# A change to a kernel

A Trainium2 kernel in Tile. Each change is traced through the code before it is run; then its result is given, and at the end why.

## The inputs

From the reference program:

~~~python
D_MODEL = 1024
BATCH = 1
SEQ = 1024
DEPTH = 2
DEC_BATCH = 8
DEC_SEQ = 16
PAST_LEN = 128
CHUNK = 64
N_MIXERS = 2
N_A_LAYERS = (DEPTH + 1) // 2
N_B_LAYERS = DEPTH // 2
CONV_WIDTH = 4
EPS = 1e-6
D_RNN = D_MODEL
LRU_BLOCKS = 4
LRU_BLOCK_W = D_RNN // LRU_BLOCKS
LRU_C = 8.0
SSD_EXPAND = 2
D_INNER = SSD_EXPAND * D_MODEL
SSD_HEAD_DIM = 64
SSD_HEADS = D_INNER // SSD_HEAD_DIM
SSD_GROUPS = 4
SSD_HPG = SSD_HEADS // SSD_GROUPS
SSD_STATE = 128
SSD_GN = SSD_GROUPS * SSD_STATE
SSD_CONV_DIM = D_INNER + 2 * SSD_GN
SSD_IN_DIM = D_INNER + SSD_CONV_DIM + SSD_HEADS
D_FF = -(-8 * D_MODEL // (3 * 256)) * 256
kernel_name = 'hybrid_rglru_ssd_stream_step'
~~~

The reference program's inputs, by name, type and shape:

~~~text
x_prompt: float32 [1, 1024, 1024]
x_sample: float32 [8, 16, 1024]
state_lru_conv: float32 [1, 8, 3, 1024]
state_lru_h: float32 [1, 8, 1024]
state_ssd_conv: float32 [1, 8, 3, 3072]
state_ssd: float32 [1, 8, 32, 64, 128]
norm_mix_pre: float32 [2, 1024]
norm_mix_post: float32 [2, 1024]
norm_ffn_pre: float32 [2, 1024]
norm_ffn_post: float32 [2, 1024]
lru_w_in: float32 [1, 1024, 2048]
lru_conv_w: float32 [1, 4, 1024]
lru_conv_b: float32 [1, 1024]
lru_w_r: float32 [1, 4, 256, 256]
lru_b_r: float32 [1, 4, 256]
lru_w_i: float32 [1, 4, 256, 256]
lru_b_i: float32 [1, 4, 256]
lru_lambda: float32 [1, 1024]
lru_w_out: float32 [1, 1024, 1024]
ssd_w_in: float32 [1, 1024, 5152]
ssd_conv_w: float32 [1, 4, 3072]
ssd_conv_b: float32 [1, 3072]
ssd_dt_bias: float32 [1, 32]
ssd_a_log: float32 [1, 32]
ssd_d: float32 [1, 32]
ssd_norm: float32 [1, 2048]
ssd_w_out: float32 [1, 2048, 1024]
ffn_w_gate: float32 [2, 1024, 2816]
ffn_w_up: float32 [2, 1024, 2816]
ffn_w_down: float32 [2, 2816, 1024]
~~~

## The kernel

This version passes the check below. Parts that the changes do not touch are left out, as marked.

~~~python
from contextlib import ExitStack
import numpy as np
import concourse.bass as bass
import concourse.tile as tile
from concourse import bass_utils, mybir
from concourse._compat import with_exitstack
F32 = mybir.dt.float32
F32R = mybir.dt.float32r
I32 = mybir.dt.int32
AF = mybir.ActivationFunctionType
ALU = mybir.AluOpType
P = 128
D = 1024
KD = 8
SEQ, NS, LS = 1024, 8, 16
T = SEQ + NS * LS
TB, NTB = 384, 3
QB = 288
TH = T // 2
NQ = SEQ + NS * (LS + 3)
NPAD = NQ + 3
QC = NQ // 3
SQ0 = SEQ + 3
RW = 1180
DFF = 2816
NFF = DFF // P
NF0 = 4
CHUNKS = [[0]] + [[2 * c + 1, 2 * c + 2] for c in range(5)]
DIN = 2048
NG, HPG, HD, NST = 4, 8, 64, 128
NH = NG * HPG
NT = T // P
NC = SEQ // P
EPS = 1e-6
TAIL = (0, 0, 2)
RATE = 0.4
SSD_ORDER = [(x[0], int(x[1])) for x in "x0 x1 x2 z0 x3 z1 z2 z3".split()]
MUL, ADD, SUB, MIN, MAX = ALU.mult, ALU.add, ALU.subtract, ALU.min, ALU.max
LRU_UNITS = ("rec.0 rec.1 rec.2 rec.3 gate.0 rec.4 rec.5 gate.1 rec.6 rec.7 gate.2 gbr.0 gbr.1 gate.3 "
# ... lines 40 to 43 left out
    def ffn(l):
        r = [(n, l, f) for f in (0, 1, 2, 3, 0, 1, *range(4, NFF)) for n in ("fg", "fu")]
        return r + [("fd", l, b, h) for bs in CHUNKS for h in range(2) for b in bs]
# ... lines 47 to 54 left out
    def mt(a, c0):
        return a[:, c0:c0 + P].reshape(KD, P, P).transpose(1, 0, 2).reshape(P, 1024)
# ... lines 57 to 90 left out
PV = {}
# ... lines 92 to 96 left out
NPV = _o
LRU0, SSD0, DT0 = PV["lcw"][0], PV["scw"][0], PV["dtb"][0]
NPK = LRU0 + max(SSD0 - LRU0, DT0 - SSD0)
CS = {}
# ... lines 101 to 104 left out
NCS = _o
def fm(v):
    n = v.shape[0] // P
    return v.reshape(n, P, *v.shape[1:]).swapaxes(0, 1).reshape(P, -1)
def lay_inputs(w):
    w = {k: np.asarray(v) for k, v in w.items()}
    x = np.concatenate([w["x_prompt"].reshape(SEQ, D), w["x_sample"].reshape(NS * LS, D)], axis=0)
    xt = np.ascontiguousarray(x.T).reshape(KD, P, T).transpose(1, 0, 2)
    wu = np.stack([lay_unit(d, w) for d in plan()])
    pv = np.zeros((P, NPV), np.float32)
    def put(n, a):
        pv[:, PV[n][0]:PV[n][1]] = a
# ... lines 117 to 131 left out
    same = i[:, None] // LS == i[None, :] // LS
    up = i[:, None] <= i[None, :]
    cs = np.concatenate([np.eye(P), up, up & same, np.ones((P, 1)),
                         i[:, None] // LS == np.arange(NS)[None, :]], axis=1).astype(np.float32)
    scs = fm(w["state_ssd_conv"][0].transpose(2, 0, 1)).reshape(P, 24, 24).transpose(1, 0, 2)
    lcs = w["state_lru_conv"][0].transpose(2, 0, 1).reshape(KD, P, 24)
    s0 = w["state_ssd"][0].reshape(NS, NG, HPG * HD, NST).transpose(1, 0, 3, 2)
    return {k: np.ascontiguousarray(v) for k, v in
            dict(xt=xt, wu=wu, pv=pv, cs=cs, lcs=lcs, scs=scs, s0=s0).items()}
IN_SHAPES = dict(xt=(P, KD, T), wu=(len(plan()), P, 1024), pv=(P, NPV), cs=(P, NCS), lcs=(KD, P, 24), scs=(24, P, 24),
                 s0=(NG, NS, P, 512))
OUT_SHAPES = dict(yt=(P, KD, T), lco=(KD, P, 27), lho=(KD, P, 9), sco=(24, P, 27), sp=(NG, P, 512),
                  ss=(NG, NS, P, 512))
def lay_outputs(r):
    y = r["yt"].transpose(1, 0, 2).reshape(D, T).T
    lco = r["lco"].reshape(D, 9, 3).transpose(1, 2, 0)
    lho = r["lho"].reshape(D, 9).T
    sco = r["sco"].reshape(3072, 9, 3).transpose(1, 2, 0)
    sp = r["sp"].transpose(0, 2, 1).reshape(1, 1, NH, HD, NST)
    ss = r["ss"].transpose(1, 0, 3, 2).reshape(1, NS, NH, HD, NST)
    c = np.ascontiguousarray
    return (c(y[:SEQ].reshape(1, SEQ, D)), c(y[SEQ:].reshape(NS, LS, D)),
            c(lco[None, :1]), c(lho[None, :1]), c(sco[None, :1]), c(sp),
            c(lco[None, 1:]), c(lho[None, 1:]), c(sco[None, 1:]), c(ss))
def seg(tb):
    return tb * TB, TB if tb < 2 else SEQ - 2 * TB
class Op:
    __slots__ = ("engine", "name", "args", "kw", "reads", "writes", "cost", "ins", "after")
def cols(a):
    n = 1
    for _, m in a.ap[1:]:
        n *= m
    return n
# ... lines 165 to 186 left out
class Recorder:
    ENGINES = ("tensor", "vector", "scalar", "gpsimd", "sync")
    def __init__(self, nc):
        self.nc, self.ops = nc, []
        for e in self.ENGINES:
            setattr(self, e, Recorder.Engine(self, e))
    class Engine:
        def __init__(self, rec, engine):
            self.rec, self.engine = rec, engine
        def __getattr__(self, name):
            def call(*args, **kw):
                return self.rec.add(self.engine, name, args, kw)
            return call
    def add(self, engine, name, args, kw):
        op = Op()
        op.engine, op.name, op.args, op.kw, op.after, op.ins = engine, name, args, kw, [], None
        aps = [("out", a) if j == 0 else ("in", a) for j, a in enumerate(args)] + list(kw.items())
        aps = [(k, a) for k, a in aps if hasattr(a, "tensor") and hasattr(a, "ap")]
        op.writes = [(a.tensor.name, box(a)) for k, a in aps if k == "out"]
# ... lines 206 to 223 left out
    def latest_starts(self, slots):
# ... lines 225 to 227 left out
        def hit(b, c):
            return all(x0 < y1 and y0 < x1 for (x0, x1), (y0, y1) in zip(b, c))
        first, users = {}, {}
        for j, op in enumerate(ops):
            pre = set()
            for n, b in op.reads:
# ... lines 234 to 250 left out
        for tag, (names, bufs) in slots.items():
# ... lines 252 to 256 left out
        t, pe = 0.0, {}
        for j, op in enumerate(ops):
            if op.engine == "tensor":
                pe[j] = t
# ... lines 261 to 269 left out
    def emit(self, tc, slots):
        late, first = self.latest_starts(slots)
        rank = sorted(range(len(late)), key=late.__getitem__)
        prio = [0] * len(late)
        for r, j in enumerate(rank):
            prio[j] = r
        info = mybir.DependencyInfo(mybir.DependencyClass.NoSync, mybir.DependencyReason.DATA)
        gate = {}
        for names, _ in slots.values():
            names = sorted(names, key=first.get)
            gate.update({b: a for a, b in zip(names, names[1:])})
        for j, op in enumerate(self.ops):
            with tc.high_priority(tc.tile_snap_priority() - prio[j]):
                op.ins = getattr(getattr(self.nc, op.engine), op.name)(*op.args, **op.kw).ins
            for n, _ in op.writes:
                if n in gate:
                    tc.add_manual_dep(op.ins, self.ops[first[gate[n]]].ins.name, info, reason="slot order")
            for o in op.after:
                tc.add_manual_dep(op.ins, o.ins.name, info, reason="issue order")
def inside(c, b):
    return all(y0 <= x0 and x1 <= y1 for (x0, x1), (y0, y1) in zip(c, b))
class Block:
    n = TB
    def __init__(self, t, s="hl"):
        self.t = [t.row(F32R, s) for _ in range(5)] + [t.get(t.tp, "last", TB, F32R, s, 3)]
    def part(self, k, lo):
        i = k + 8 * lo
        return self.t[i // 3][:, i % 3 * TB:(i % 3 + 1) * TB]
    def pieces(self, k):
        return [(slice(0, TB), self.part(k, 0), self.part(k, 1))]
class Quarters:
    n = QB
    def __init__(self, tiles, b):
        self.tiles, self.b = tiles, b
    def part(self, k, lo):
        return self.tiles[self.b, k // 4, lo][:, k % 4 * QB:(k % 4 + 1) * QB]
class Across:
    def __init__(self, t, tiles, tb):
        self.cuts = []
        a, end = tb * TB, (tb + 1) * TB
        while a < end:
            b = a // QB
            e = min(end, (b + 1) * QB)
            self.cuts.append((Quarters(tiles, b), slice(a - tb * TB, e - tb * TB), slice(a - b * QB, e - b * QB)))
            for half in range(2):
                for lo in range(2):
                    if (b, half, lo) not in tiles:
                        tiles[b, half, lo] = t.row(F32R, "hq")
            a = e
    def pieces(self, k):
        return [(src, q.part(k, 0)[:, dst], q.part(k, 1)[:, dst]) for q, src, dst in self.cuts]
class Trunk:
    def __init__(self, ctx, tc, i, o):
        self.tc, self.nc, self.i, self.o = tc, Recorder(tc.nc), i, o
        self.cp = ctx.enter_context(tc.tile_pool(name="cp", bufs=1))
        self.wp = ctx.enter_context(tc.tile_pool(name="wp", bufs=8))
        self.rp = ctx.enter_context(tc.tile_pool(name="rp", bufs=32))
        self.tp = ctx.enter_context(tc.tile_pool(name="tp", bufs=6))
        self.sm = ctx.enter_context(tc.tile_pool(name="sm", bufs=2))
        self.pm = ctx.enter_context(tc.tile_pool(name="pm", bufs=4, space=bass.MemoryType.PSUM))
        self.px = ctx.enter_context(tc.tile_pool(name="px", bufs=4, space=bass.MemoryType.PSUM))
        self.dr = ctx.enter_context(tc.tile_pool(name="dr", bufs=1, space=bass.MemoryType.DRAM))
# ... lines 332 to 343 left out
        self.slots = {}
    def nm(self, s):
        self.uid += 1
        return f"{s}_{self.uid}"
    def get(self, pool, tag, n, dt, s, bufs=None):
        t = pool.tile([P, n], dt, tag=tag, name=self.nm(s), bufs=bufs)
        self.slots.setdefault(tag, ([], bufs or pool.bufs))[0].append(t.tensor.name)
        return t
    def row(self, dt=F32, s="row"):
        return self.get(self.rp, "row", RW, dt, s)
    def tmp(self, n=TB, dt=F32, s="tmp"):
        return self.get(self.tp, "tmp", n, dt, s, 3)
    def ntmp(self, tag):
        return self.get(self.tp, tag, TB, F32, tag, {"npost": 3, "npre": 2}[tag])
    def psm(self):
        return self.get(self.pm, "mm", 512, F32, "mm")
    def psx(self, tag="aux"):
        return self.get(self.px, tag, 512, F32, tag, {"aux": 3, "one": 1}[tag])
    def half(self, tag, dt):
        return self.get(self.wp, tag, 512, dt, tag, 4 if tag == "wr" else 8)
    def fill(self):
        while self.n_raw < len(self.entries):
# ... lines 366 to 369 left out
            for a in range(n):
                for h in range(2):
                    r = self.half("wr", F32)
                    self.nc.sync.dma_start(r, self.i["wu"][u + a][:, h * 512:(h + 1) * 512])
                    t.append(r)
            self.raws[self.n_raw] = t
            self.raw_out += 2 * n
            self.n_raw += 1
    def split_w(self, r):
        nc = self.nc
        h, l = self.half("wh", F32R), self.half("wl", F32R)
        nc.scalar.copy(h, r)
        nc.vector.tensor_tensor(out=l, in0=r, in1=h.bitcast(F32), op=SUB)
        return h, l
    def pump(self):
# ... lines 385 to 387 left out
        G = self.nc.gpsimd
# ... lines 389 to 413 left out
    def take(self, *want, ahead=True):
        assert self.units[self.n_take] == want, (self.units[self.n_take], want)
        u = self.n_take
        n = 7 if want[0] == "fg" and want[2] >= NF0 else 2
        self.n_take += 2 if n == 7 else 1
        while len(self.preps.get(u, ())) < n:
            self.pump()
        if ahead and n == 2:
            while self.n_entry < len(self.entries) and self.entries[self.n_entry][0] <= self.n_take:
                self.pump()
        return self.preps.pop(u)
    def mm3(self, ps, wh, wl, rh, rl, first, last):
        mm = self.nc.tensor.matmul
        o = mm(ps, wh, rh, start=first, stop=False)
        self.n_mm += 3
        for g in [g for g in self.gates if g[0] <= self.n_mm]:
            o.after.append(g[1])
            self.gates.remove(g)
        mm(ps, wh, rl, start=False, stop=False)
        mm(ps, wl, rh, start=False, stop=last)
    def gemm(self, w, act):
        ps = self.psm()
        if id(act) in self.norms:
            sums, bc = self.norms.pop(id(act))
            self.gates += [(self.n_mm + 27, sums), (self.n_mm + 51, bc)]
        for k in range(KD):
            (wh, wl), c = w[k // 4], slice(k % 4 * P, (k % 4 + 1) * P)
            self.mm3(ps[:, :act.n], wh[:, c], wl[:, c], act.part(k, 0), act.part(k, 1), k == 0, k == KD - 1)
        return ps
    def split_k(self, pieces, src, scale=None, k=0):
        nc = self.nc
        for c, h, l in pieces:
            a = src[:, c]
            if scale is None:
                nc.scalar.copy(h, a)
                o = nc.vector.tensor_tensor(out=l, in0=a, in1=h.bitcast(F32), op=SUB)
            else:
                g = self.pv("g", scale * 8 + k)
                nc.scalar.activation(h, a, AF.Copy, scale=g)
                o = nc.vector.scalar_tensor_tensor(out=l, in0=a, scalar=g, in1=h.bitcast(F32), op0=MUL, op1=SUB)
        return o
    def split(self, srcs, scale=None, root=None):
        hl = Block(self)
        for k in range(KD):
            o = self.split_k(hl.pieces(k), srcs[k], scale, k)
            if k > 1 and root is not None:
                o.after.append(root)
        return hl
    def sumsq(self, srcs, tag, tail=0):
        nc = self.nc
        n = len(srcs) - tail
        def sq(out, a):
            nc.scalar.activation(out, a, AF.Square)
        s = self.ntmp(tag)
        sq(s, srcs[0])
        for j, a in enumerate(srcs[1:], 1):
            if j == n:
                yield s
# ... lines 472 to 479 left out
    def rstd_bc(self, parts, n, tag, tail=0):
        nc = self.nc
        V = nc.vector
        pt = self.psx("one" if tag == "npre" else "aux")
        pb, ps = pt[:, :TB], pt[:, TB:TB + 3]
        mm = []
        for j, s in enumerate(parts):
            for c in range(3):
                mm.append(nc.tensor.matmul(ps[:, c:c + 1], s[:, c * P:(c + 1) * P], self.ones,
# ... lines 489 to 495 left out
        for _ in range(3):
# ... lines 497 to 504 left out
    def load_x(self, tb, src):
        ts = []
        for k in range(0, KD, 3):
            n = min(3, KD - k)
            r = self.row(s="x")
            self.nc.sync.dma_start(r[:, :n * TB].rearrange("p (k t) -> p k t", k=n),
                                   src[:, k:k + n, tb * TB:(tb + 1) * TB])
            ts.append(r)
        return ts
    def xk(self, xt, k):
        return xt[k // 3][:, k % 3 * TB:(k % 3 + 1) * TB]
    def store_x(self, tb, k, xt, dst):
        if k % 3 == 2 or k == KD - 1:
            n = k % 3 + 1
            self.nc.sync.dma_start(dst[:, k + 1 - n:k + 1, tb * TB:(tb + 1) * TB],
                                   xt[k // 3][:, :n * TB].rearrange("p (k t) -> p k t", k=n))
    def pre_sum(self, xt):
        return list(self.sumsq([self.xk(xt, k) for k in range(KD)], "npre"))
    def pre_rstd(self, tb, s, tail=0):
        if tb == 0:
            self.rs_next = self.row(s="rstd")
        pb = self.rstd_bc(s, D, "npre", tail)
        self.nc.scalar.copy(self.rs_next[:, tb * TB:(tb + 1) * TB], pb)
    def first_rstd(self, tb, xt):
        xk = [self.xk(xt[tb], k) for k in range(KD)]
        self.pre_rstd(tb, list(self.sumsq(xk[:4], "npost")) + list(self.sumsq(xk[4:], "npre")), 1)
    def boundary(self, tb, rows, xin, gpost, gpre, xout, quarters=None):
        nc = self.nc
        V = nc.vector
        c = slice(tb * TB, (tb + 1) * TB)
        xt = self.load_x(tb, xin)
        pb = self.rstd_bc(self.sumsq([r[:, c] for r in rows], "npost", TAIL[tb]), D, "npost",
                          TAIL[tb])
        self.gates.append((self.n_mm + 33, self.norm[0]))
# ... lines 539 to 549 left out
        for k in range(KD):
            r, x = rows[k][:, c], self.xk(xt, k)
            order.append(V.scalar_tensor_tensor(out=r, in0=r, scalar=self.pv("g", gpost * 8 + k), in1=pb,
                                                op0=MUL, op1=MUL))
# ... lines 554 to 571 left out
    def in_order(self, ops):
        for a, b in zip(ops, ops[1:]):
            b.after.append(a)
    def scaled(self, out, ps, tb, lo=0, hi=TB):
        self.times_rs(out, ps[:, lo:hi], tb * TB + lo, hi - lo)
    def times_rs(self, out, i, t0, n):
        r = self.rs[:i.shape[0], t0:t0 + n]
        if len(out.shape) == 3:
            i, r = (a.rearrange("p (b s) -> p b s", s=LS) for a in (i, r))
        self.nc.vector.tensor_tensor(out=out, in0=i, in1=r, op=MUL)
    def pv(self, n, j, w=1):
        a = PV[n][0] + j
        if a >= SSD0:
            a -= SSD0 - LRU0
        return self.pvt[:, a:a + w]
    def cst(self, n):
        return self.cs[:, CS[n][0]:CS[n][1]]
    def evac_pad(self, ps, row, tb):
        nc = self.nc
        c0, n = seg(tb)
        self.scaled(row[:, 3 + c0:3 + c0 + n], ps, tb, 0, n)
        if tb == 2:
            v = row[:, SQ0:SQ0 + 152].rearrange("p (b s) -> p b s", s=19)
            self.scaled(v[:, :, 3:19], ps, tb, n, TB)
    def pad_row(self, src):
        nc = self.nc
        state = self.get(self.sm, "cst", 24, F32, "cst", 3)
        nc.sync.dma_start(state, src)
        row = self.row(s="pad")
        v = row[:, SQ0:SQ0 + 152].rearrange("p (b s) -> p b s", s=19)
        nc.gpsimd.memset(row[:, 0:3], 0.0)
        nc.gpsimd.tensor_copy(v[:, :, 0:3], state.rearrange("p (b s) -> p b s", s=3))
        return row
    def conv(self, row, out, cw, cb, state):
        nc = self.nc
        cso = self.get(self.sm, "cso", 27, F32, "cso", 2)
        v = row[:, SQ0:SQ0 + 152].rearrange("p (b s) -> p b s", s=19)
        nc.gpsimd.tensor_copy(cso[:, 0:3], row[:, SEQ:SEQ + 3])
        nc.gpsimd.tensor_copy(cso[:, 3:27].rearrange("p (b s) -> p b s", s=3), v[:, :, 16:19])
        nc.sync.dma_start(state, cso)
        nc.scalar.activation(out[:, :NQ], row[:, :NQ], AF.Identity, bias=cb, scale=cw[:, 0:1])
        for k in range(1, 4):
            nc.vector.scalar_tensor_tensor(out=out[:, :NQ], in0=row[:, k:k + NQ], scalar=cw[:, k:k + 1],
                                           in1=out[:, :NQ], op0=MUL, op1=ADD)
    def softplus(self, out, x, t1, t2, t3):
        nc = self.nc
        V = nc.vector
# ... lines 619 to 630 left out
    def lru(self, hn, xt):
        nc = self.nc
        V, A, G = nc.vector, nc.scalar, nc.gpsimd
        lt = self.lt
        nlam, spos, sneg = lt[:, 0:8], lt[:, 8:16], lt[:, 16:24]
        V.tensor_scalar(out=nlam, in0=self.pv("lam", 0, 8), scalar1=-1.0, scalar2=None, op0=MUL)
        t = self.tmp(24, s="lt")
        self.softplus(spos, nlam, t[:, 0:8], t[:, 8:16], t[:, 16:24])
        V.tensor_scalar(out=spos, in0=spos, scalar1=8.0, scalar2=None, op0=MUL)
        V.tensor_scalar(out=sneg, in0=spos, scalar1=-1.0, scalar2=None, op0=MUL)
        recs, xcs, xch, xcl, held = {}, {}, {}, {}, []
        def rec_tb(w, m, tb, ps=None):
            if m not in recs:
                recs[m] = self.pad_row(self.i["lcs"][m])
            ps = ps if ps is not None else self.gemm(w, hn[tb])
            self.evac_pad(ps, recs[m], tb)
            if tb == 2:
                if m in (3, 5, 7):
                    held.append(m)
                else:
                    conv(m)
        def conv(m):
            xcs[m] = self.row(s="xc")
            self.conv(recs.pop(m), xcs[m], self.pv("lcw", m * 4, 4), self.pv("lcb", m), self.o["lco"][m])
        def gate_split(k):
            for m in (2 * k, 2 * k + 1):
                xch[m], xcl[m] = self.row(F32R, "xch"), self.row(F32R, "xcl")
                A.copy(xch[m][:, :NQ], xcs[m][:, :NQ])
                V.tensor_tensor(out=xcl[m][:, :NQ], in0=xcs[m][:, :NQ], in1=xch[m][:, :NQ].bitcast(F32), op=SUB)
        def gate(w, k):
# ... lines 661 to 663 left out
            order = []
            for j, m in enumerate(ms):
                r[m], i[m] = self.row(s="r"), self.row(s="i")
                for dst, o, b in ((r[m], 0, "lbr"), (i[m], 256, "lbi")):
# ... lines 668 to 685 left out
            for m in ms:
# ... lines 687 to 697 left out
                G.tensor_copy(lho[:, 1:9], vx[:, :, 15])
                nc.sync.dma_start(self.o["lho"][m], lho)
            self.in_order(order)
        def gbr_tb(w, m, tb):
            ps = self.gemm(w, hn[tb])
            t = self.tmp(s="gelu")
            self.scaled(t, ps, tb)
            A.activation(t, t, AF.Gelu_apprx_tanh)
            c0, n = seg(tb)
            x = xcs[m]
            V.tensor_tensor(out=x[:, c0:c0 + n], in0=x[:, c0:c0 + n], in1=t[:, :n], op=MUL)
            if tb == 2:
                vx = x[:, SQ0:SQ0 + 152].rearrange("p (b s) -> p b s", s=19)[:, :, 0:LS]
                V.tensor_tensor(out=vx, in0=vx, in1=t[:, n:TB].rearrange("p (b s) -> p b s", s=LS), op=MUL)
# ... lines 712 to 759 left out
    def sums(self, l, j, k, xin, gpre):
        nc = self.nc
        V = nc.vector
        t = self.row(s="sx")[:, :4 * QB]
        v = t.rearrange("p (i h t) -> p i h t", i=2, h=2)
        for i in range(2):
            t0 = i * TH + j * QB
            nc.sync.dma_start(v[:, i], xin[:, k::4, t0:t0 + QB])
        for h in range(2):
            nc.scalar.activation(v[:, :, h], v[:, :, h], AF.Copy, scale=self.pv("g", gpre * 8 + k + 4 * h))
# ... lines 770 to 776 left out
        nc.vector.tensor_tensor(out=lo, in0=t, in1=h.bitcast(F32), op=SUB)
        return {n: tuple(a[:, i * QB:(i + 1) * QB] for a in (h, lo)) for i, n in enumerate(("s2", "s4", "s3", "s1"))}
    def ffn(self, l, quarters, xin, xout, gin, gpre):
        nc = self.nc
        V, A, G = nc.vector, nc.scalar, nc.gpsimd
        self.rs = self.rs_next
        blocks = [Quarters(quarters, b) for b in range(4)]
        def store(f, t0, a):
            nc.sync.dma_start(self.act[l][:, f, t0:t0 + QB], a)
        def up_tb(wg, wu, f, b):
            pg, pu = self.gemm(wg, blocks[b]), self.gemm(wu, blocks[b])
            t = self.tmp(QB, s="silu")
            self.times_rs(t, pg[:, :QB], b * QB, QB)
            A.activation(t, t, AF.Silu)
            V.tensor_tensor(out=t, in0=t, in1=pu[:, :QB], op=MUL)
            self.times_rs(t, t, b * QB, QB)
            store(f, b * QB, t)
        def strassen(w, f, j, step):
# ... lines 795 to 797 left out
            X, W = self.psm()[:, :QB], self.psm()[:, :QB]
            def prod(i, ps, of, first=True):
                step()
                wh, wl = w[i]
                for k in range(4):
                    c = slice(k * P, (k + 1) * P)
                    rh, rl = of(k)
                    mm = nc.tensor.matmul
                    mm(ps, wh[:, c], rh, start=first and k == 0, stop=False, skip_group_check=True)
                    mm(ps, wh[:, c], rl, start=False, stop=False, skip_group_check=True)
                    mm(ps, wl[:, c], rh, start=False, stop=k == 3, skip_group_check=True)
# ... lines 809 to 814 left out
            Y = self.psx()[:, :QB]
            prod(2, Y, sm("s2"))
            V.tensor_tensor(out=e0, in0=e0, in1=Y, op=ADD)
            prod(3, X, plain(j, 1), False)
            self.times_rs(e3, X, t1, QB)
            A.activation(e3, e3, AF.Silu)
            prod(4, W, sm("s1"), False)
            V.tensor_tensor(out=e2, in0=e0, in1=W, op=ADD)
            G.tensor_tensor(out=e0, in0=e0, in1=e1, op=ADD)
            G.tensor_tensor(out=e1, in0=e2, in1=e1, op=SUB)
            N = self.psx()[:, :QB]
            prod(5, N, plain(2 + j, 1))
            V.tensor_tensor(out=e0, in0=e0, in1=N, op=ADD)
            self.times_rs(e0, e0, t2, QB)
            A.activation(e0, e0, AF.Silu)
            V.tensor_tensor(out=e0, in0=e0, in1=e2, op=MUL)
            self.times_rs(e0, e0, t2, QB)
            store(f, t2, e0)
            Q = self.psm()[:, :QB]
            prod(6, Q, sm("s4"))
            V.tensor_tensor(out=e1, in0=e1, in1=Q, op=ADD)
            V.tensor_tensor(out=e1, in0=e1, in1=e3, op=MUL)
            self.times_rs(e1, e1, t1, QB)
            store(f, t1, e1)
        for tb in range(NTB):
            self.norms[id(blocks[tb])] = self.pres[tb]
        S = {}
        for fs, bs in (((0, 1), (0, 1)), ((2, 3), range(4)), ((0, 1), (2, 3))):
            ws = [(self.take("fg", l, f), self.take("fu", l, f, ahead=f != fs[-1])) for f in fs]
            for b in bs:
                for w, f in zip(ws, fs):
                    up_tb(*w, f, b)
                    if b == 3 and f == 0:
                        for _ in range(4):
                            self.pump()
            if 2 in fs:
                for k in range(4):
                    S[0, k] = self.sums(l, 0, k, xin, gin)
        for k in range(4):
            S[1, k] = self.sums(l, 1, k, xin, gin)
        for f in range(NF0, NFF):
            w = self.take("fg", l, f)
            for j in range(2):
                strassen(w, f, j, self.pump if j else lambda: None)
        res = []
        def load(bs, behind=None):
            r = []
            for f in (2 * b + q for b in bs for q in range(2)):
                a, h, lo = self.row(s="act"), self.row(F32R, "ah"), self.row(F32R, "al")
                nc.sync.dma_start(a[:, :T], self.act[l][:, f, :])
                o = A.copy(h[:, :T], a[:, :T])
                if behind is not None:
                    o.after.append(behind)
                V.tensor_tensor(out=lo[:, :T], in0=a[:, :T], in1=h[:, :T].bitcast(F32), op=SUB)
                r.append((h, lo))
            return r
        def down_tb(ws, act, h, tb, first):
            c = slice(tb * TB, (tb + 1) * TB)
            for m in range(4):
                ps = self.psm()
                n = len(act)
                for q in range(n):
                    wh, wl = ws[q // 2][q % 2]
                    cs = slice(m * P, (m + 1) * P)
                    self.mm3(ps[:, :TB], wh[:, cs], wl[:, cs], act[q][0][:, c], act[q][1][:, c], q == 0, q == n - 1)
                d = 4 * h + m
                if first:
                    self.copied = A.copy(acc[d][:, c], ps[:, :TB])
                else:
                    V.tensor_tensor(out=acc[d][:, c], in0=acc[d][:, c], in1=ps[:, :TB], op=ADD)
        act = load(CHUNKS[0])
        acc = [self.row(s="acc") for _ in range(KD)]
        for n, bs in enumerate(CHUNKS):
            if n < len(CHUNKS) - 1:
                if n:
                    nxt = load(CHUNKS[n + 1])
                for h in range(2):
                    wd = [self.take("fd", l, b, h) for b in bs]
                    for tb in range(NTB):
                        down_tb(wd, act, h, tb, n == 0)
                        if n + h + tb == 0:
                            nxt = load(CHUNKS[1], self.copied)
                act = nxt
                continue
            wd = [[self.take("fd", l, b, h) for b in bs] for h in range(2)]
            for tb in range(NTB):
                for h in range(2):
                    down_tb(wd[h], act, h, tb, False)
                res.append(self.boundary(tb, acc, xin, l * 4 + 3, gpre, xout))
        return res
    def dt_tb(self, w, hn, tb):
        if tb == 0:
            self.dtr = self.row(s="dtr")
        ps = self.gemm(w, hn[tb])
        self.scaled(self.dtr[:NH, tb * TB:(tb + 1) * TB], ps[:NH], tb)
    def dt_prep(self, rows):
        nc = self.nc
        V, A, G = nc.vector, nc.scalar, nc.gpsimd
        raw = self.dtr
        pt = self.psx()
        for c in range(NT):
            nc.tensor.transpose(pt[:, c * NH:(c + 1) * NH], raw[:NH, c * P:(c + 1) * P], self.ident[:NH, :NH])
        n = NT * NH
        q = self.row(s="dtq")
        dt, acs, dec, bd = (q[:, j * n:(j + 1) * n] for j in range(4))
        par = self.tmp(2 * NH, s="par")
        nc.sync.dma_start(par, self.i["pv"][:, DT0:])
        r1 = self.row(s="dt1")
        t1, t2, t3, xr = (r1[:, j * n:(j + 1) * n] for j in range(4))
        V.tensor_tensor(out=xr.rearrange("p (c h) -> p c h", h=NH), in0=pt[:, :n].rearrange("p (c h) -> p c h", h=NH),
                        in1=par[:, :NH].unsqueeze(1).to_broadcast([P, NT, NH]), op=ADD)
        self.softplus(dt, xr, t1, t2, t3)
        a = t2[:, :NH]
        A.activation(a, par[:, NH:], AF.Exp)
        dA = xr
        V.scalar_tensor_tensor(out=dA.rearrange("p (c h) -> p c h", h=NH), in0=dt.rearrange("p (c h) -> p c h", h=NH),
                               scalar=-1.0, in1=a.unsqueeze(1).to_broadcast([P, NT, NH]), op0=MUL, op1=MUL)
        yield
        k = NC * NH
        pa = self.psx()
        nc.tensor.matmul(pa[:, :k], self.cst("U"), dA[:, :k], start=True, stop=True)
        nc.tensor.matmul(pa[:, k:n], self.cst("Ub"), dA[:, k:n], start=True, stop=True)
        A.copy(acs, pa[:, :n])
        pb = self.psx()
        ones = self.ones.to_broadcast([P, P])
        bones = t1[:, :P]
        V.tensor_copy(bones.rearrange("p (b s) -> p b s", s=LS), self.cst("sm").unsqueeze(2).to_broadcast([P, NS, LS]))
        nc.tensor.matmul(pb[:, :k], ones, dA[:, :k], start=True, stop=True)
        nc.tensor.matmul(pb[:, k:n], bones, dA[:, k:n], start=True, stop=True)
        V.tensor_tensor(out=dec, in0=pb[:, :n], in1=acs, op=SUB)
        A.activation(dec, dec, AF.Exp)
        A.activation(bd[:, :k], pb[:, :k], AF.Exp)
        dm = t3[:, :NS * NH]
        for b in range(NS):
            V.tensor_scalar(out=dm[:, b * NH:(b + 1) * NH], in0=dA[:, k:n], scalar1=self.cst("sm")[:, b:b + 1],
                            scalar2=None, op0=MUL)
        pc = self.psx()
        nc.tensor.matmul(pc[:, :NS * NH], ones, dm, start=True, stop=True)
        bds = []
        for h in range(2):
            v = rows[4 + h][:, 1024:1024 + NS * NH // 2].rearrange("p (b h) -> p b h", b=NS)
            A.activation(v, pc[:, :NS * NH].rearrange("p (b h) -> p b h", b=NS)[:, :, h * NH // 2:(h + 1) * NH // 2], AF.Exp)
            bds.append(v)
        aT = self.row(s="aT")
        for c in range(NT):
            if c % 4 == 0:
                pd = self.psx()
            nc.tensor.matmul(pd[:NH, (c % 4) * P:(c % 4 + 1) * P], dA[:, c * NH:(c + 1) * NH],
                             self.cst("U" if c < NC else "Ub"), start=True, stop=True)
            if c % 4 == 3 or c == NT - 1:
                c0 = c // 4 * 4
                A.copy(aT[:NH, c0 * P:(c + 1) * P], pd[:NH, :(c + 1 - c0) * P])
        nc.sync.dma_start(self.acd, aT[:NH, :T])
        yield dt, acs, dec, bd, bds
    def core(self, g, q5, rows):
        nc = self.nc
        V, A, G, M = nc.vector, nc.scalar, nc.gpsimd, nc.tensor
        dt, acs, dec, bd, bds = q5
        srow = rows[5]
        last = []
        for c in range(NT):
            smp = c == NC
            tcol = slice(c * P, (c + 1) * P)
            xb = rows[c % 2]
            xbv = xb[:, :768].rearrange("p (a t) -> p a t", a=6)
            nc.sync.dma_start(xbv, self.xbc[g][:, :, tcol])
            ab = rows[2 + c % 2][:, :1024]
            abv = ab.rearrange("p (h t) -> p h t", h=HPG)
            nc.sync.dma_start(abv, self.acd[g * HPG:(g + 1) * HPG, tcol].partition_broadcast(P))
            Bf, Cf = xb[:, 0:P], xb[:, P:2 * P]
            btok, cbm = xb[:, 768:896], xb[:, 896:1024]
            hc = c * NH + g * HPG
            px = self.psx()
            for t in range(4):
                o = M.transpose(px[:, t * P:(t + 1) * P], xb[:, 256 + t * P:256 + (t + 1) * P], self.ident)
                o.after += last
            pb = self.psx("one")
            M.transpose(pb[:, 0:P], Bf, self.ident).after += last
            M.matmul(pb[:, P:2 * P], Bf, Cf, start=True, stop=True)
            xx = rows[4]
            xdt, xw = xx[:, 0:512], xx[:, 512:1024]
            v3 = lambda a: a.rearrange("p (h d) -> p h d", h=HPG)
            V.tensor_tensor(out=v3(xdt), in0=v3(px[:, :512]),
                            in1=dt[:, hc:hc + HPG].unsqueeze(2).to_broadcast([P, HPG, HD]), op=MUL)
            V.tensor_tensor(out=v3(xw), in0=v3(xdt),
                            in1=dec[:, hc:hc + HPG].unsqueeze(2).to_broadcast([P, HPG, HD]), op=MUL)
            A.copy(btok, pb[:, 0:P])
            V.tensor_tensor(out=cbm, in0=pb[:, P:2 * P], in1=self.cst("Ub" if smp else "U"), op=MUL)
            mt = rows[6 + c % 2][:, :1024]
            mv = mt.rearrange("p (h t) -> p h t", h=HPG)
            for h in range(HPG):
                V.tensor_scalar(out=mv[:, h, :], in0=abv[:, h, :], scalar1=acs[:, hc + h:hc + h + 1], scalar2=0.0,
                                op0=SUB, op1=MIN)
            A.activation(mt, mt, AF.Exp)
            V.tensor_tensor(out=mv, in0=mv, in1=cbm.unsqueeze(1).to_broadcast([P, HPG, P]), op=MUL)
            off = 0 < c < NC
            if off:
                A.activation(ab, ab, AF.Exp)
                V.tensor_tensor(out=abv, in0=abv, in1=Cf.unsqueeze(1).to_broadcast([P, HPG, P]), op=MUL)
            if smp:
                sb = []
                for b in range(0, NS, 2):
                    s = self.row(s="sb")[:, :1024].rearrange("p (b n) -> p b n", b=2)
                    nc.sync.dma_start(s, self.i["s0"][g, b:b + 2].rearrange("b p n -> p b n"))
                    sb += [s[:, 0, :], s[:, 1, :]]
                cm = ab[:, :256].rearrange("p (q j t) -> p q j t", q=4, j=2)
                cv = Cf.rearrange("p (q j t) -> p q j t", q=4, j=2)
                ea, ys = ab[:, 256:256 + HPG], ab[:, 512:1024]
                G.memset(ab[:, :256], 0.0)
                for j in range(2):
                    G.tensor_copy(cm[:, :, j, j * LS:(j + 1) * LS], cv[:, :, j, :])
                A.activation(ea, acs[:, hc:hc + HPG], AF.Exp)
            yield
            if smp:
                po = self.psx()
                for j in range(2):
                    for q in range(4):
                        M.matmul(po[q * 32:(q + 1) * 32], cm[:, q, j, :], sb[2 * q + j], start=j == 0, stop=j == 1)
                V.tensor_tensor(out=v3(ys), in0=v3(po), in1=ea.unsqueeze(2).to_broadcast([P, HPG, HD]), op=MUL)
            py = self.psx()
            for t in range(4):
                hs = (2 * t, 2 * t + 1)
                o = [py[j * HD:(j + 1) * HD, t * P:(t + 1) * P] for j in range(2)]
                for j, h in enumerate(hs):
                    M.matmul(o[j], xdt[:, h * HD:(h + 1) * HD], mt[:, h * P:(h + 1) * P], start=True, stop=not (off or smp))
                if smp:
                    M.matmul(py[:, t * P:(t + 1) * P], ys[:, t * P:(t + 1) * P], self.ident, start=False, stop=True)
                elif off:
                    for j, h in enumerate(hs):
                        M.matmul(o[j], S[:, h * HD:(h + 1) * HD], ab[:, h * P:(h + 1) * P], start=False, stop=True)
            yt = xb[:, 256:768]
            for t in range(4):
                tt = slice(t * P, (t + 1) * P)
                V.scalar_tensor_tensor(out=yt[:, tt], in0=xb[:, 256 + t * P:256 + (t + 1) * P],
                                       scalar=self.pv("sd", g * 4 + t), in1=py[:, tt], op0=MUL, op1=ADD)
            nc.sync.dma_start(self.ysc[g][:, :, tcol], yt.rearrange("p (k t) -> p k t", k=4))
            if not smp:
                pst = self.psx()
                last = [M.matmul(pst, btok, xw, start=True, stop=True)]
                if c == 0:
                    S = srow[:, 0:512]
                    A.copy(S, pst)
                else:
                    S2 = srow[:, (c % 2) * 512:(c % 2) * 512 + 512]
                    V.tensor_tensor(out=v3(S2), in0=v3(S),
                                    in1=bd[:, hc:hc + HPG].unsqueeze(2).to_broadcast([P, HPG, HD]), op=MUL)
                    V.tensor_tensor(out=S2, in0=S2, in1=pst, op=ADD)
                    S = S2
                if c == NC - 1:
                    nc.sync.dma_start(self.o["sp"][g], S)
            else:
                for b in range(NS):
                    bm = self.tmp(P, s="bm")
                    V.tensor_scalar(out=bm, in0=btok, scalar1=self.cst("sm")[:, b:b + 1], scalar2=None, op0=MUL)
                    pst = self.psx()
                    M.matmul(pst, bm, xw, start=True, stop=True)
                    V.tensor_tensor(out=v3(sb[b]), in0=v3(sb[b]),
                                    in1=bds[g // 2][:, b, g % 2 * HPG:(g % 2 + 1) * HPG].unsqueeze(2).to_broadcast([P, HPG, HD]), op=MUL)
                    V.tensor_tensor(out=sb[b], in0=sb[b], in1=pst, op=ADD)
                    nc.sync.dma_start(self.o["ss"][g, b], sb[b])
            yield
    def ssd(self, hn, xin, xout):
        nc = self.nc
        V, A, G = nc.vector, nc.scalar, nc.gpsimd
        recs = {}
        def conv_tb(w, g, a, tb):
            mt = a * 4 + g if a == 4 else (20 + g if a == 5 else g * 4 + a)
            if (g, a) not in recs:
                recs[g, a] = self.pad_row(self.i["scs"][mt])
            ps = self.gemm(w, hn[tb])
            r = recs[g, a]
            self.evac_pad(ps, r, tb)
            if tb == 2:
                xc = self.row(s="xc")
                self.conv(r, xc, self.pv("scw", mt * 4, 4), self.pv("scb", mt), self.o["sco"][mt])
                A.activation(r[:, :SEQ], xc[:, :SEQ], AF.Silu)
                vx = xc[:, SQ0:SQ0 + 152].rearrange("p (b s) -> p b s", s=19)[:, :, 0:LS]
                A.activation(r[:, SEQ:T].rearrange("p (b s) -> p b s", s=LS), vx, AF.Silu)
                slot = {4: 0, 5: 1}.get(a, a + 2)
                nc.sync.dma_start(self.xbc[g][:, slot, :], r[:, :T])
                recs.pop((g, a))
        nc.sync.dma_start(self.pvt[:, LRU0:LRU0 + DT0 - SSD0], self.i["pv"][:, SSD0:DT0])
        self.rs = self.rs_next
        names = lambda g: [(("B", g), 4), (("C", g), 5)] + [(("x", g, t), t) for t in range(4)]
        steps = iter(())
        credit, a_done, b_done = 0, 0, 0
        def advance(n, ready):
            nonlocal credit, a_done, b_done
            credit = min(credit + n, 2)
            while credit >= 1 and b_done < ready * NT:
                if a_done > b_done:
                    next(steps)
                    b_done += 1
                    credit -= 1
                if a_done < ready * NT:
                    next(steps)
                    a_done += 1
        def zs(g):
            while b_done < (g + 1) * NT:
                advance(1, ready)
            ss = self.row(s="ssq")
            ys = []
            for t in range(4):
                w = self.take("z", g, t)
                y = self.row(s="y")
                ys.append(y)
                nc.sync.dma_start(y[:, :T], self.ysc[g][:, t, :])
                for tb in range(NTB):
                    c = slice(tb * TB, (tb + 1) * TB)
                    ps = self.gemm(w, hn[tb])
                    advance(RATE, ready)
                    z = self.tmp(s="z")
                    self.scaled(z, ps, tb)
                    A.activation(z, z, AF.Silu)
                    V.tensor_tensor(out=y[:, c], in0=y[:, c], in1=z, op=MUL)
                    if t == 0:
                        A.activation(ss[:, c], y[:, c], AF.Square)
                    else:
                        q = self.tmp(s="ysq")
                        A.activation(q, y[:, c], AF.Square)
                        V.tensor_tensor(out=ss[:, c], in0=ss[:, c], in1=q, op=ADD)
            for tb in range(NTB):
                c = slice(tb * TB, (tb + 1) * TB)
                pb = self.rstd_bc([ss[:, c]], 512, "npost")
                for t in range(4):
                    V.scalar_tensor_tensor(out=ys[t][:, c], in0=ys[t][:, c], scalar=self.pv("sng", g * 4 + t),
                                           in1=pb, op0=MUL, op1=MUL)
            for t in range(4):
                nc.sync.dma_start(self.ysc2[g][:, t, :], ys[t][:, :T])
        ready = 0
        for kind, g in SSD_ORDER:
            if kind == "z":
                zs(g)
                continue
            us = names(g)
            if g == 0:
                wdt = self.take("dt")
                ws = [(self.take(*n), a) for n, a in us[:3]]
                for tb in range(NTB):
                    self.dt_tb(wdt, hn, tb)
                    for w, a in ws:
                        conv_tb(w, g, a, tb)
                us = us[3:]
            for n, a in us:
                w = self.take(*n)
                for tb in range(NTB):
                    conv_tb(w, g, a, tb)
                    advance(RATE, ready)
                if n == ("x", 0, 1):
                    rows = []
                    prep = self.dt_prep(rows)
                    next(prep)
                if n == ("x", 0, 2):
                    rows += [self.row(s="core") for _ in range(8)]
                    q5 = next(prep)
                    steps = (None for j in range(NG) for _ in self.core(j, q5, rows))
            ready += 1
        acc, res = [], {}
        for s in range(2):
            yr = []
            for t in range(KD):
                r = self.row(s="yr")
                nc.sync.dma_start(r[:, :T], self.ysc2[2 * s + t // 4][:, t % 4, :])
                yr.append(r)
            yh = [self.split([r[:, tb * TB:(tb + 1) * TB] for r in yr]) for tb in range(NTB)]
            for half in range(2):
                ms = range(4 * half, 4 * half + 4)
                ws = [self.take("sout", s, m) for m in ms]
                for tb in range(NTB):
                    c = slice(tb * TB, (tb + 1) * TB)
                    for w, m in zip(ws, ms):
                        ps = self.gemm(w, yh[tb])
                        if s == 0:
                            if tb == 0:
                                acc.append(self.row(s="acc"))
                            A.copy(acc[m][:, c], ps[:, :TB])
                        else:
                            V.tensor_tensor(out=acc[m][:, c], in0=acc[m][:, c], in1=ps[:, :TB], op=ADD)
                    if s and half:
                        self.boundary(tb, acc, xin, 5, 6, xout, res)
        return res
    def run(self):
        nc = self.nc
        self.pvt = self.cp.tile([P, NPK], F32, tag="pv", name="pvt")
        self.cs = self.cp.tile([P, NCS], F32, tag="cs", name="cs")
        self.ident, self.ones = self.cst("ident"), self.cst("ones")
        self.xs = [self.dr.tile([P, KD, T], F32, tag=f"xs{j}", name=f"xs{j}") for j in range(3)]
        self.xbc = [self.dr.tile([P, 6, T], F32, tag=f"xbc{g}", name=f"xbc{g}") for g in range(NG)]
        self.ysc = [self.dr.tile([P, 4, T], F32, tag=f"ysc{g}", name=f"ysc{g}") for g in range(NG)]
        self.ysc2 = [self.dr.tile([P, 4, T], F32, tag=f"ysd{g}", name=f"ysd{g}") for g in range(NG)]
        self.act = [self.dr.tile([P, NFF, T], F32, tag=f"act{l}", name=f"act{l}") for l in range(2)]
        self.acd = self.dr.tile([NH, T], F32, tag="acd", name="acd")
        self.lt = self.cp.tile([P, 24], F32, tag="lt", name="lt")
        warm = self.lt[:, 0:1]
        nc.vector.memset(warm, 0.0)
        nc.scalar.activation(warm, warm, AF.Copy)
        xt = [[self.row(s="x") for _ in range(3)]]
        load = lambda k: nc.sync.dma_start(self.xk(xt[0], k), self.i["xt"][:, k, :TB])
        first = []
        w = []
        for half in range(2):
            r, wh, wl = self.half("wr", F32), self.half("wh", F32R), self.half("wl", F32R)
            w.append((wh, wl))
            for c in (slice(0, 256), slice(256, 512)) if half == 0 else (slice(0, 512),):
                first.append(nc.sync.dma_start(r[:, c], self.i["wu"][0][:, half * 512 + c.start:half * 512 + c.stop]))
                if not half and not c.start:
                    first.append(nc.sync.dma_start(self.pvt[:, :64], self.i["pv"][:, :64]))
                    first.append(load(0))
                nc.scalar.copy(wh[:, c], r[:, c])
                nc.vector.tensor_tensor(out=wl[:, c], in0=r[:, c], in1=wh[:, c].bitcast(F32), op=SUB)
        first += [load(k) for k in range(1, KD)]
        self.in_order(first)
        self.preps[0] = w
        self.n_raw = self.n_entry = 1
        nc.sync.dma_start(self.pvt[:, LRU0:SSD0], self.i["pv"][:, LRU0:SSD0])
        nc.sync.dma_start(self.cs, self.i["cs"])
        hn = [self.split([self.xk(xt[0], k) for k in range(KD)], 0)]
        while self.n_entry < 4:
            self.pump()
        for tb in (1, 2):
            xt.append(self.load_x(tb, self.i["xt"]))
            if tb == 2:
                self.first_rstd(0, xt)
            hn.append(self.split([self.xk(xt[tb], k) for k in range(KD)], 0, self.root if tb == 2 else None))
        hn = self.lru(hn, xt)
        hn = self.ffn(0, hn, self.xs[0], self.xs[1], 2, 4)
        hn = self.ssd(hn, self.xs[1], self.xs[2])
        self.ffn(1, hn, self.xs[2], self.o["yt"], 6, None)
        assert self.n_take == len(self.units)
        self.nc.emit(self.tc, self.slots)
@with_exitstack
def trunk_kernel(ctx: ExitStack, tc: tile.TileContext, ins: dict, outs: dict):
    Trunk(ctx, tc, ins, outs).run()
def kernel(**inputs):
    import concourse.bacc as bacc
    nc = bacc.Bacc("TRN2", target_bir_lowering=False, num_devices=1)
    arrays = lay_inputs(inputs)
    ins = {n: nc.dram_tensor(f"in_{n}", a.shape, F32, kind="ExternalInput").ap() for n, a in arrays.items()}
    outs = {n: nc.dram_tensor(f"out_{n}", s, F32, kind="ExternalOutput").ap() for n, s in OUT_SHAPES.items()}
    with tile.TileContext(nc, schedule_with_timeline_sim=True) as tc:
        trunk_kernel(tc, ins, outs)
    r = bass_utils.run_bass_kernel_spmd(nc, [{f"in_{n}": a for n, a in arrays.items()}], core_ids=[0])
    return lay_outputs({n: np.asarray(r.results[0][f"out_{n}"]) for n in OUT_SHAPES})
~~~

## The check

Each version is built for the chip and then run in the instruction-level simulator with its race detector on. The run must end, and the outputs must be finite and agree with the reference within bounds. A version can fail by a data race, a semaphore race, a deadlock, NaN or inf, wrong values, a read of memory that it has not written, or a refusal by the build. The simulator fills memory that was never written with NaN and refuses most reads of bytes that still belong to an earlier tile. Tile gives a tile its slot at its first write; tiles of one tag take their slots in the order in which the code first writes them, while other ready work may be reordered; a deadlock over slots is found when the kernel is built. The race detector takes semaphore waits and drains, with what follows from them, as order. Queue order serves between TensorE's matmuls and transposes, except in the row-tile case below; on another engine it does not order a compute instruction's write after an earlier compute instruction's read, whatever the distance. It also counts as data races, when nothing orders them, two engines on one PSUM bank and 32-partition quadrant, reads included; two matmuls from different row tiles of one tiling mode into one bank and quadrant; and two Pool instructions in which different Q7 cores both read or both write the same 16 partitions, the cores being counted from each operand's start partition. A wait on an engine's compute instruction covers its earlier compute instructions. Most reads of SBUF or PSUM bytes last written under another tensor's name are refused, padding included.

## Change 1, to the kernel above

~~~diff
--- before.py
+++ after.py
@@ -1064,7 +1064,7 @@
                     nc.sync.dma_start(self.o["sp"][g], S)
             else:
                 for b in range(NS):
-                    bm = self.tmp(P, s="bm")
+                    bm = rows[(2, 3, 6, 7)[b % 4]][:, 1024:1024 + P]
                     V.tensor_scalar(out=bm, in0=btok, scalar1=self.cst("sm")[:, b:b + 1], scalar2=None, op0=MUL)
                     pst = self.psx()
                     M.matmul(pst, bm, xw, start=True, stop=True)
@@ -1113,12 +1113,11 @@
             while b_done < (g + 1) * NT:
                 advance(1, ready)
             ss = self.row(s="ssq")
-            ys = []
-            for t in range(4):
+            ys = [self.row(s="y") for _ in range(4)]
+            for t, y in enumerate(ys):
+                nc.sync.dma_start(y[:, :T], self.ysc[g][:, t, :])
+            for t, y in enumerate(ys):
                 w = self.take("z", g, t)
-                y = self.row(s="y")
-                ys.append(y)
-                nc.sync.dma_start(y[:, :T], self.ysc[g][:, t, :])
                 for tb in range(NTB):
                     c = slice(tb * TB, (tb + 1) * TB)
                     ps = self.gemm(w, hn[tb])
~~~

### Trace

1. The diff, by hunk.
- Hunk 1 (`core`, sample branch): `bm` leaves tag `tmp` (3 slots) and becomes columns 1024:1152 of core rows 2, 3, 6, 7, chosen by `b % 4`.
- Hunk 2 (`zs`): the four `y` tiles of tag `row` (32 slots) and their loads from `ysc[g]` move ahead of the `take("z", g, t)` loop.

2. Bounds of `bm`. The view ends at 1024 + 128 = 1152, and `RW = 1180`. The row is F32 in SBUF, so it is a legal VectorE output and a legal stationary operand of shape [128, 128].

3. Does `bm` overlap other data in those rows? `ab = rows[2 + c % 2][:, :1024]` and `mt = rows[6 + c % 2][:, :1024]` stop at column 1024. `cm`, `ea` and `ys` in `core` are views inside `ab`. The only data printed past column 1024 is `bds`, at `rows[4 + h][:, 1024:1024 + NS * NH // 2]`, which is rows 4 and 5. The tuple (2, 3, 6, 7) leaves both out, and `xb` uses rows 0 and 1.

4. Is `bm` written before it is read, under its own name? `V.tensor_scalar(out=bm, in0=btok, ...)` writes all 128 partitions and 128 columns. `M.matmul(pst, bm, xw, start=True, stop=True)` then reads exactly that box.

5. The loop by hand. b=0 uses row 2, b=1 row 3, b=2 row 6, b=3 row 7, b=4 row 2 again, and b=7 row 7. At b=4 VectorE overwrites what the b=0 matmul read. Is that ordered? Tile tracks write-after-read on the tile. There is also a chain if the scheduler keeps `V.tensor_tensor(out=sb[b], in0=sb[b], in1=pst, op=ADD)` at b=0 ahead of the b=4 write on VectorE, since it waits on that matmul; nothing but priority places it there. The next group's b=0 against this group's b=4 is the same tracked pair.

6. Do added dependencies on rows 2, 3, 6, 7 form a cycle? Suppose tracking is per whole tile. Each edge still points from a later recorded instruction to an earlier one, and the rows already hold their slots from c=0 and c=1 of group 0. No slot wait is added. Removing 32 `bm` tiles from `tmp` shortens that tag's slot-order chain and takes no data wait with it, because `btok`, `xw` and `pst` keep their own dependencies.

7. Hunk 2, is `ysc[g]` complete when it is loaded? `while b_done < (g + 1) * NT: advance(1, ready)` still precedes the loads. For z0 the loop runs until `b_done` is 9. The ninth second half holds the last `dma_start(self.ysc[g][:, :, tcol], ...)`, for c=8. For z3 it runs until `b_done` is 36. All T = 1152 columns are written before the four reads, and `y[:, :T]` fits in 1180.

8. The order of first writes on `row` changes. Before: y0, ss, y1, y2, y3, with `sb` rows between them when `advance(RATE, ready)` crosses a sample chunk. After: y0, y1, y2, y3, then ss at `A.activation(ss[:, c], y[:, c], AF.Square)`. `ss` is created first but written fifth. `emit` sorts with `names = sorted(names, key=first.get)`, so the gates follow write order rather than creation order. The lines that fill `first` in `latest_starts` are left out.

9. Does the peak on `row` exceed 32? Long-lived rows in `ssd`:
- `hn`: 3 blocks × 5 = 15, assuming three Blocks from `boundary`
- core rows: 8
- `dtq`: 1
- `rs`: 1

That is 25. `zs` adds ss and four y, giving 30, which the old code also reached at t=3. The sample chunk adds four `sb` rows, so 30 + 4 = 34 if it falls inside `zs`.

10. Can a sample chunk fall inside `zs`? Before z0, `advance` runs 9 times in x0 with ready=0, so nothing steps and credit caps at 2. It then runs 18 times each in x1 and x2. The credit is about 2 + 14.4, minus capping at `b_done` = 9 in x1. x1 yields about 9 steps and x2 about 7, so `b_done` is near 16 at z0.
- In z0, 12 × 0.4 = 4.8 steps take `b_done` from about 16 to 21. The first half of step 18 (group 1, c=8) is recorded when `b_done` reaches 17, about the third call, at t=0 or 1.
- `sb` is then live through step 18, about t=1.

11. Count at that point. The old code held ss, y0 and perhaps y1, so 25 + 3 + 4 = 32 at most. The new code holds ss and y0 to y3, so 25 + 5 + 4 = 34.

12. Can a slot free in time? The y rows are read only after the `rstd_bc` loop at the end of `zs`. That loop needs the gemms of t=1 to 3, which do not read `sb`. The scheduler may reorder ready work, so the `sb` loads could wait until zs ends.
- No `row` tile of z0 is first written after `sb` any longer.
- The `aux` tag chains them instead. `po`, `py` and `pst` of step 18 are first written before the `psx("aux")` tile in z0's `rstd_bc`, and the gate orders that tile behind them.
- `po` needs all four `sb` rows, and only two slots are free.
- The y rows are released only after that `rstd_bc`, which closes a cycle.

13. Weighing. Hunk 1 closes on every check. The forecast fault is a slot deadlock on `row` in z0, found at build. It rests on the count of 25 and on the position of step 18, and `boundary`, `pump` and part of `rstd_bc` are left out. A smaller resident count would remove it.

Verdict before the run: it deadlocks (chance of passing: 35 in 100).

### Result

The version deadlocked.

~~~text
DeadlockException: Deadlock detected!
Tile cst_2194_2292 (needed by I-18284, InstDMACopy from kernel.py::283) is waiting for a slot of tag 'cst' of pool 'sm' (bufs=3); all of that tag's slots are held by cst_2139_2237, cst_2160_2258, cst_2177_2275.
Tile sb_2059_2157 (needed by I-17270, InstDMACopy from kernel.py::283) is waiting for a slot of tag 'row' of pool 'rp' (bufs=32); all of that tag's slots are held by core_1775_1873, core_1776_1874, core_1777_1875, core_1778_1876, core_1779_1877, core_1780_1878, core_1781_1879, core_1782_1880, dtq_1759_1857, hl_1605_1703, hl_1606_1704, hl_1607_1705, hl_1608_1706, hl_1609_1707, hl_1643_1741, hl_1644_1742, hl_1645_1743, hl_1646_1744, hl_1647_1745, hl_1680_1778, hl_1681_1779, hl_1682_1780, hl_1683_1781, hl_1684_1782, rstd_1640_1738, sb_2057_2155, sb_2058_2156, ssq_2037_2135, y_2038_2136, y_2039_21 [cut]
Tile aux_2076_2174 (needed by I-17376, InstMatmult from kernel.py::283) is waiting for a slot of tag 'aux' of pool 'px' (bufs=3); all of that tag's slots are held by aux_2072_2170, aux_2073_2171, aux_2075_2173.
Tile wh_2205_2303 (needed by I-18421, InstTensorCopy from kernel.py::283) is waiting for a slot of tag 'wh' of pool 'wp' (bufs=8); all of that tag's slots are held by wh_2133_2231, wh_2135_2233, wh_2154_2252, wh_2156_2254, wh_2171_2269, wh_2173_2271, wh_2188_2286, wh_2190_2288.
Tile wr_2209_2307 (needed by I-18425, InstDMACopy from kernel.py::283) is waiting for a slot of tag 'wr' of pool 'wp' (bufs=4); all of that tag's slots are held by wr_2175_2273, wr_2176_2274, wr_2192_2290, wr_2193_2291.
Tile mm_2163_2261 (needed by I-18026, InstMatmult from kernel.py::283) is waiting for a slot of tag 'mm' of pool 'pm' (bufs=4); all of that tag's slots are held by mm_2141_2239, mm_2146_2244, mm_2147_2245, mm_2162_2260.
If the tiles on a line above must be live at the same time, raise bufs= for their tag or give some of them another tag.
  line 1253, in kernel: with tile.TileContext(nc, schedule_with_timeline_sim=True) as tc:
~~~

## Trying a fix

Steps 11 and 12 found it. The `row` line, cut after `y_2039`, shows 25 residents, `ssq_2037` and two `sb`, with `sb_2059` waiting. Core rows 1, 3, 5 and 7 are idle below column 1024 in chunk 8, so `sb` can live there and the early loads stay.

~~~diff
--- before.py
+++ after.py
@@ -1015,5 +1015,5 @@
                 sb = []
                 for b in range(0, NS, 2):
-                    s = self.row(s="sb")[:, :1024].rearrange("p (b n) -> p b n", b=2)
+                    s = rows[b + 1][:, :1024].rearrange("p (b n) -> p b n", b=2)
                     nc.sync.dma_start(s, self.i["s0"][g, b:b + 2].rearrange("b p n -> p b n"))
                     sb += [s[:, 0, :], s[:, 1, :]]
~~~

The `row` peak inside `zs` falls from 34 to 30 wherever the sample chunk lands. The risk is overlap: rows 1, 3 and 7 hold chunk 7's `xb`, `ab` and `mt`, and row 5 its state, but every use is recorded before the new loads, so Tile orders them. `bm` and `bds` start at column 1024, beyond `sb`; the next group rewrites these rows later. Left-out lines remain a small risk. Chance of passing: 88 in 100.

The patched version passed the check.

The run confirms that four fewer tiles of `row` at the sample chunk end the deadlock; the patched version was not run on a chip. The patch cures the fault and keeps both hunks. It gives up an overlap: the `s0` loads now wait for chunk 7's last uses of those rows, the state's store from row 5 included, and the next group's writes to those rows wait for the stores to `ss`. No other printed place needs the same mend.

## Why change 1 failed

The rule comes from the code: `emit` chains first writes of a tag in recorded order, so a tile that needs a slot must not wait on a release that stands behind its own work, through any tag. Before the change `y = self.row(s="y")` and its load, the first write that takes the slot, stood inside the `t` loop. Few y rows were live with `sb`, and the later ones could wait until the `ss` stores freed it.

On a chip. The build stops while the instructions are being ordered, so no program exists and nothing reaches a chip.

The trace in hindsight. Steps 11 and 12 decided it. One sentence of step 12 is false: the y rows are not read only after the `rstd_bc` loop, since `V.tensor_tensor(out=y[:, c], in0=y[:, c], in1=z, op=MUL)` and the `Square` read them in the `t` loop. What holds is that their last reads, the stores to `ysc2`, come after it, so the release that step 12 needs stands.

Step 10's counts are slightly off: by `advance`, x1 takes 8 steps and x2 about 8, the cap of 9 does not bind in x1, and z0 goes from about 16 to 20, not 21. Its placement of the sample chunk early in z0 holds.

Step 9 assumed three Blocks from the left-out `boundary`; the message's list bears out 25. The `aux` link of step 12 stands on the printed `pt = self.psx("one" if tag == "npre" else "aux")`, called with "npost", on the gates in `emit`, and on the `aux` slots: the matmul into `pst` does not itself read `sb`, but the message shows all three slots held and `aux_2076` waiting.

The patched version keeps the `bm` change, beside `sb` in rows 3 and 7, and passes, which settles steps 2 to 6 for the check. The chance given was high for a count two over.

To carry over. When a change moves first writes of a tag earlier, as by hoisting loads out of a loop that also advances a generator, add all tiles of that tag that can then be live together against `bufs`. If they exceed it, check whether every release that could free a slot waits, directly or through the slots and order of any tag, on the work that lacks one.
